# A change to a kernel

A Trainium2 kernel in raw Bass. Each change is traced through the code before it is run; then its result is given, and at the end why.

## The inputs

From the reference program:

~~~python
D_MODEL = 1024
BATCH = 1
SEQ = 512
DEPTH = 2
H_A = 8
D_A = 64
H_I = 4
D_I = 64
TOPK_MAX = 256
H_B = 4
D_B = 64
D_FF = 2816
CONV_W = 3
PLE_DIM = 256
ROPE_THETA = 10000.0
Q_BLOCK = 128
EPS = 1e-6
W_A = H_A * D_A
W_B = H_B * 2 * D_B
N_IN = W_A + D_A + D_A + H_I * D_I + D_I + H_I + 2 * (H_B * 2 * D_B) + W_B + 2 * D_MODEL
N_MEM = 256
MIX_WIDTH = D_MODEL
N_GROUPS = 4
GROUP_WIDTH = MIX_WIDTH // N_GROUPS
CONF_WIDTH = 31
HG_HEADS = 4
HG_DK = GROUP_WIDTH // HG_HEADS
HG_DV = GROUP_WIDTH // HG_HEADS
HG_CHUNK = 64
SC_WIDTH = 3
MLA_HEADS = 4
MLA_NOPE = 64
MLA_ROPE = 32
MLA_V = GROUP_WIDTH // MLA_HEADS
MLA_Q_LORA = 256
MLA_KV_LORA = 128
ROPE_BASE = 10000.0
XA_HEADS = 4
XA_HEAD_DIM = 64
D_FF_2 = -(-8 * D_MODEL // (3 * 256)) * 256
A_COLS = 2 * GROUP_WIDTH
B_COLS = 5 * GROUP_WIDTH
C_COLS = 3 * GROUP_WIDTH
D_COLS = MLA_Q_LORA + MLA_KV_LORA + MLA_ROPE
IN_COLS = A_COLS + B_COLS + C_COLS + D_COLS
_drawn_inputs = setup_inputs
def setup_inputs(seed=0):
    out = dict(first_inputs(seed))
    for name, value in second_inputs(seed + 1).items():
        if name != "x":
            out[name + "_2"] = value
    return out
def setup_inputs(seed=0):
    import zlib
    import numpy as np
    out = dict(_drawn_inputs(seed))
    spreads = {}
    factors = {'g_qa': 5.93,
     'g_ka': 5.137,
     'g_ple_norm': 3.36,
     'g_mix_2': 4.262,
     'a_dw_b_2': 6.914,
     'a_ln_g_2': 8.0,
     'a_ln_b_2': 8.0,
     'h_onorm_g_2': 8.0,
     'c_dw_b_2': 8.0,
     'm_qa_g_2': 8.0,
     'm_kva_g_2': 8.0,
     'm_qn_g_2': 8.0,
     'm_kn_g_2': 8.0,
     'g_branch_2': 7.024,
     'g_xq_2': 8.0,
     'g_mem_2': 8.0,
     'x_qn_g_2': 8.0,
     'x_kn_g_2': 8.0,
     'g_ffn_2': 8.0}
    for name, (base, spread) in spreads.items():
        noise = np.random.default_rng([zlib.crc32(name.encode()), seed]).standard_normal(out[name].shape)
        drawn = base * np.exp(spread * noise) if base else spread * noise
        out[name] = __import__('jax').numpy.asarray(drawn.astype(out[name].dtype))
    for name, factor in factors.items():
        out[name] = (out[name] * factor).astype(out[name].dtype)
    return out
~~~

## The kernel

This version passes the check below. Parts that the changes do not touch are left out, as marked.

~~~python
import numpy as np
import concourse.bass as bass
from concourse import mybir
F32 = mybir.dt.float32
F32R = mybir.dt.float32r
I32 = mybir.dt.int32
U8 = mybir.dt.uint8
ALU = mybir.AluOpType
ACT = mybir.ActivationFunctionType
LOG_EXP = "natural_log_exp_and_others"
AX = mybir.AxisListType
P = 128
# ... lines 13 to 198 left out
for _n, _w in (("ident", P), ("ones", P), ("heads", P), ("rot", P), ("causal", SEQ), ("cos", SEQ), ("sin", SEQ),
               ("rot_mla", P), ("per_head", 12), ("inv", 1), ("eps", 1), ("half_pi", 1)):
    CONST.add(_n, _w)
def constants():
# ... lines 203 to 207 left out
    put("ones", 1.0)
    put("heads", np.kron(np.eye(2), np.ones((64, 64))))
# ... lines 210 to 220 left out
    put("sin", np.tile(np.sin(ang).T, (4, 1)))
# ... lines 222 to 231 left out
    put("rot_mla", np.kron(np.eye(4), rot))
    put("inv", inv2)
    put("eps", EPS)
# ... lines 235 to 265 left out
        self.sem, self.raw, self.high, self.low, self.tiles, self.total = sem, raw, high, low, tiles, len(tiles)
# ... lines 267 to 302 left out
class Norms:
    def __init__(self, sem, items, roots, banks, eps):
        self.sem, self.items, self.roots, self.banks, self.eps = sem, items, roots, banks, eps
# ... lines 306 to 312 left out
    def act(self, act, after_squares=None):
        sem, n = self.sem, 0
        def root(i):
# ... lines 316 to 320 left out
            act.activation(self.roots[i % 2][0:p, 0:w], self.banks[i % 2][0:p, 0:w], ACT.Sqrt,
                           scale=1.0 / it["features"], bias=self.eps[0:p, :]).then_inc(sem("norm_root"), 1)
# ... lines 323 to 334 left out
    def pe(self, pe):
        sem, n = self.sem, 0
        for i, it in enumerate(self.items):
# ... lines 338 to 346 left out
            pe.matmul(self.banks[i % 2][0:p, 0:w], it["ones"][0:p, 0:p], sq, start=True, stop=True).then_inc(sem("norm_summed"), 1)
# ... lines 348 to 352 left out
        sem, sq = self.sem, self.items[i]["squares"]
# ... lines 354 to 361 left out
        sem = self.sem
# ... lines 363 to 389 left out
class Prep:
    def __init__(self, sem, name, xs, gain, pairs, acc, squares):
        self.sem, self.name, self.xs, self.gain, self.pairs, self.acc, self.squares = sem, name, xs, gain, pairs, acc, squares
# ... lines 393 to 412 left out
    def total(self, pe, bank, ones, carried=False):
        if not carried:
            pe.wait_ge(self.sig("added"), KC - 1)
        pe.matmul(bank, ones, self.acc, start=True, stop=True).then_inc(self.sig("total"), 1)
    def rstd(self, act, out, bank, eps):
        act.wait_ge(self.sig("total"), 1)
        act.activation(out, bank, ACT.Ln, scale=1.0 / D, bias=eps).then_inc(self.sig("log"), 1)
        act.wait_ge(self.sig("log"), 1)
        act.activation(out, out, ACT.Exp, scale=-0.5).then_inc(self.sig("rstd"), 1)
# ... lines 422 to 424 left out
    def __init__(self, dve, sem, scores, top8, work, done=0, announced=False):
        self.dve, self.sem, self.scores, self.top8, self.work, self.done, self.steps = dve, sem, scores, top8, work, done, 0
# ... lines 427 to 450 left out
def build(nc, x_in, w1, small1, const_in, p_in, w2, small2, masks_in, mem_in, pos_in, out):
    sem = Semaphores(nc)
# ... lines 453 to 457 left out
    S = sb("slots", [P, SLOTS, SEQ])
# ... lines 459 to 465 left out
    tmp = sb("tmp", [P, 10, SEQ])
    TR = twin("tmp_r", tmp_at, [P, 10, SEQ])
    pt_at = -(-nc.sbuf_base // 32) * 32
    PT = sb("PT", [P, 2, NT, SEQ])
# ... lines 470 to 481 left out
    banks = [nc.alloc_psum_tensor(f"bank{i}", [P, SEQ], F32) for i in range(8)]
    def cst(name):
        a, b = CONST.at[name]
        return const[:, a:b]
# ... lines 486 to 491 left out
    eps = cst("eps")
# ... lines 493 to 496 left out
    def x_item(gain):
        return dict(x=xs, out=[tmp[:, c, :] for c in range(KC)], gain=gain, ones=cst("ones"), features=D,
                    squares=[tmp[:, c, :] for c in range(KC)], parts=[pair(U + c, U + KC + c) for c in range(KC)])
    def norms(items):
        return Norms(sem, items, [tmp[:, 8, :], tmp[:, 9, :]], [banks[7], banks[6]], eps)
# ... lines 502 to 530 left out
    def one(heads, maps, scale, q, k, width, bias, v, m_out, out_of, n_blocks, causal, neg_lambda=None, query_col=None, out_free=None):
        return dict(heads=heads, maps=maps, scale=scale, q=q, k=k, width=width, bias=bias, v=v, m_out=m_out, out_of=out_of, n_blocks=n_blocks,
                    causal=causal, neg_lambda=neg_lambda, query_col=query_col, out_free=out_free)
    def attention_work(*kinds, side_act=None, side_dve=None, side_pool=None, side_pe=None):
# ... lines 535 to 544 left out
        biased = kinds[0]["bias"] is not None
# ... lines 546 to 609 left out
        def run_act(act):
            for step in range(N + lag + 2):
                if step < N:
                    n = step
                    a, h, g, i = units[n]
                    for m in range(a["maps"]):
# ... lines 616 to 621 left out
                        act.activation(tmp[:, E + s % 4, 0:width(n)], src, ACT.Exp, scale=by, bias=st(0 if biased else 1, s),
# ... lines 623 to 642 left out
        def run_dve(dve):
            for step in range(N + 1):
                if step < N:
                    n = step
                    a, h, g, i = units[n]
                    for m in range(a["maps"]):
                        s = first[n] + m
                        dve.wait_ge(sem("scored"), s + 1)
                        if biased:
                            if s >= 4:
                                dve.wait_ge(sem("exp_done"), s - 3)
                            dve.tensor_tensor_reduce(tmp[:, LOGIT + s % 4, 0:width(n)], banks[s % 4][:, 0:width(n)], a["bias"](i),
# ... lines 655 to 661 left out
                            dve.tensor_scalar(st(1, s), st(0, s), -a["scale"], None, ALU.mult).then_inc(sem("neg_ready"), 1)
# ... lines 663 to 699 left out
    def attention(weights, prefetch, work, before=None, first_act=None):
# ... lines 701 to 778 left out
    def first_project(layer, weights, prep):
# ... lines 780 to 783 left out
        XG, SQ, RS, T1, T2 = 0, 2, 4, 6, 8
# ... lines 785 to 804 left out
        with nc.Block() as block:
# ... lines 806 to 810 left out
            def _(pe):
                def evacuated(j):
                    pe.wait_ge(sem("xg_ready"), j + 1)
# ... lines 814 to 819 left out
                def rotate(j):
                    evacuated(j)
                    if j >= 1:
                        pe.wait_ge(sem("sin_done"), j)
                    pe.matmul(banks[2][:, :], cst("rot"), tmp[:, XG + j % 2, :], start=True, stop=True).then_inc(sem("rotated"), 1)
# ... lines 825 to 841 left out
                for j in range(NR + 1):
# ... lines 843 to 851 left out
                    if j == 2:
                        prep.total(pe, banks[7][:, :], cst("ones"), carried=True)
                        for i in range(NT):
                            mm = pe.matmul(banks[4][:, i:i + 1], prep.acc[:, i * P:i * P + P], cst("ones")[:, 0:1], start=True, stop=True)
# ... lines 856 to 869 left out
                pe.wait_ge(sem("sin_done"), NR)
                dense(pe, weights, banks[2][:, :], u_all)
            @block.scalar
            def _(act):
                act.wait_ge(sem("load_small"), 16)
                def evac(j):
                    act.wait_ge(sem("tile_done"), tile_of(j) + 1)
                    if j >= 2:
                        act.wait_ge(sem("rotated"), j - 1)
                        act.wait_ge(sem("cos_done"), j - 1)
                    gain = rope[j][1]
                    act.activation(tmp[:, XG + j % 2, :], bank_of(j)[:, :], ACT.Copy, scale=s1(gain) if gain else 1.0).then_inc(sem("xg_ready"), 1)
# ... lines 882 to 886 left out
                def root(n):
                    act.wait_ge(sem("head_biased"), n + 1)
                    r = tmp[:, RS + n % 2, :]
                    act.activation(r, r, ACT.Ln, scale=1.0 / 64).then_inc(sem("head_log"), 1)
                    act.wait_ge(sem("head_log"), n + 1)
                    act.activation(r, r, ACT.Exp, scale=-0.5).then_inc(sem("head_rstd"), 1)
                for j in range(NR + 1):
                    if j < NR:
                        weights.split_high(act, tile_of(j) + 3)
                        if j == 3:
                            prep.rstd(act, rs[:, :], banks[7][:, :], eps)
                            act.wait_ge(sem("column_total"), 1)
                            act.activation(col[:, R_COL:R_COL + NT], banks[4][:, 0:NT], ACT.Ln, scale=1.0 / D, bias=eps).then_inc(sem("column_log"), 1)
# ... lines 900 to 929 left out
            def _(dve):
# ... lines 931 to 939 left out
                def rope_sin(j):
                    dve.wait_ge(sem("rotated"), j + 1)
                    if j >= 2:
                        dve.wait_ge(sem("sum_done"), j - 1)
                    dve.tensor_tensor(tmp[:, T2 + j % 2, :], banks[2][:, :], cst("sin"), ALU.mult).then_inc(sem("sin_done"), 1)
# ... lines 945 to 1002 left out
            def _(pool):
                for j in range(NR + 2):
                    if j < NR:
                        weights.split_low(pool, tile_of(j) + 3)
                        pool.wait_ge(sem("xg_ready"), j + 1)
# ... lines 1008 to 1010 left out
                    if 1 <= j <= NR:
                        pool.wait_ge(sem("cos_done"), j)
                        pool.wait_ge(sem("sin_done"), j)
                        if j >= 3:
                            pool.wait_ge(sem("rope_done"), j - 2)
                        pool.tensor_tensor(T3[(j - 1) % 2], tmp[:, T1 + (j - 1) % 2, :], tmp[:, T2 + (j - 1) % 2, :], ALU.add).then_inc(sem("sum_done"), 1)
# ... lines 1017 to 1037 left out
    def first_attentions(layer, weights):
# ... lines 1039 to 1049 left out
        def side_pe(pe, step, place):
            if (step, place) in halves:
                gate_half(pe, weights, *halves[step, place], tile)
            if place == "turns" and step in OB_SUM:
# ... lines 1054 to 1057 left out
                pe.matmul(banks[6][:, :], cst("ones"), low[h], start=True, stop=True).then_inc(sem("ob_sum"), 1)
            if place == "values" and step > 2 * NT + 2:
                pe.wait_ge(sem("ob_log"), 2 if step == UB + 2 else 4)
        def side_act(act, step):
# ... lines 1062 to 1065 left out
            if step - 1 in OB_SUM:
                h = OB_SUM[step - 1]
                act.wait_ge(sem("ob_sum"), h + 1)
                act.activation(high[h], banks[6][:, :], ACT.Ln, scale=1.0 / P, bias=eps).then_inc(sem("ob_log"), 1)
# ... lines 1070 to 1123 left out
    def second_angles(dve):
# ... lines 1125 to 1134 left out
        ang, turns, r = cst("cos"), padded_t[:, 3, 0:SEQ], cst("sin")
# ... lines 1136 to 1144 left out
    def first_tail(layer, weights, lead):
# ... lines 1146 to 1165 left out
        with nc.Block() as block:
# ... lines 1167 to 1175 left out
            def _(pe):
# ... lines 1177 to 1211 left out
                for s in range(2 * FC):
# ... lines 1213 to 1216 left out
                    if s == 0:
                        u2.total(pe, banks[7][:, :], cst("ones"))
                down(pe, weights, hidden1, "x_down")
                pe.wait_ge(sem("p_low"), 2)
                for half in range(2):
# ... lines 1222 to 1229 left out
                    if half == 0:
                        u3.total(pe, banks[7][:, :], cst("ones"))
# ... lines 1232 to 1239 left out
            def _(act):
# ... lines 1241 to 1261 left out
                u2.rstd(act, rs[:, :], banks[7][:, :], eps)
# ... lines 1263 to 1265 left out
                def gelu(g):
# ... lines 1267 to 1269 left out
                    act.activation(tmp[:, 4 + g % 2, :], tmp[:, 2 * (g % 2), :], ACT.Gelu_apprx_tanh, bias=s1("conv_b", g)).then_inc(sem("gelu"), 1)
                    act.wait_ge(sem("conv"), 6 * (g + 1))
                    value = tmp[:, 2 * (g % 2) + 1, :]
                    act.activation(value, value, ACT.Identity, bias=s1("conv_b", FC + g)).then_inc(sem("value"), 1)
# ... lines 1274 to 1284 left out
                for c in range(KC):
# ... lines 1286 to 1296 left out
                    if c == 4 and last:
                        act.wait_ge(sem("angle_step"), 9)
                        act.activation(cst("sin"), cst("sin"), ACT.Sin).then_inc(sem("table"), 1)
                        act.activation(cst("cos"), cst("cos"), ACT.Sin, scale=-1.0, bias=cst("half_pi")).then_inc(sem("table"), 1)
# ... lines 1301 to 1303 left out
                u3.rstd(act, rs[:, :], banks[7][:, :], eps)
# ... lines 1305 to 1407 left out
                    if g >= 2:
                        pool.wait_ge(sem("hidden_low"), g - 1)
                    pool.tensor_tensor(tmp[:, 6 + g % 2, :], tmp[:, 4 + g % 2, :], tmp[:, 2 * (g % 2) + 1, :], ALU.mult).then_inc(sem("hidden"), 1)
                weights.split_low(pool, ffn + 2 * FC + 11)
                for k in range(2):
                    pool.wait_ge(sem("p_high"), k + 1)
                    pool.tensor_tensor(P_PARTS[k][1], P_RAW[k], P_PARTS[k][0].bitcast(F32), ALU.subtract).then_inc(sem("p_low"), 1)
                weights.split_low(pool, ple + 3)
                for c in range(KC):
                    weights.split_low(pool, ple_tile(c) + 3)
                    pool.wait_ge(sem("ple_product"), c + 1)
                    pool.tensor_tensor(S[:, X + c, :], S[:, X + c, :], GATED[c % 2], ALU.add).then_inc(sem("x_added"), 1)
                weights.split_low(pool, end + 3)
        sem.stage_end()
    for layer in range(DEPTH):
        first_project(layer, weights, lead)
        first_attentions(layer, weights)
        lead = next_u(layer + 1, *((PT[:, 1, 2, :], [PT[:, 1, 3, :], tmp[:, 7, :]]) if layer + 1 < DEPTH else (tmp[:, 0, :], [tmp[:, 1, :], tmp[:, 2, :]])))
        first_tail(layer, weights, lead)
    F, Q, K, V, Q_B, K_B = 24, 28, 32, 36, 40, 44
    CQ, CKV, KR, G, GA, GB, XIN, TAP_A = 48, 50, 51, 52, 52, 54, 54, 56
    Y, SCANNED, MQ, MK, MV = 8, 40, 16, 20, 40
    LATENT = [pair(24, 27), pair(25, 14), pair(26, 15)]
    LATENT_SQ, LATENT_R = (16, 17, 18), (19, 20)
    G_MAX, G_DIF, G_EXP, G_SUM, G_INV, LOW, ONE_LOW = 0, 4, 12, 20, 24, 28, 32
    QUERY_R, EPS96 = 36, 54
    B_R, DEVIATION, KEY_R = 36, 44, (45, 46, 47, 38)
    NL = len(LEVELS)
    PAD = 15
    def second_mixer(layer, weights, prep):
        base = DEPTH * FIRST_TILES + layer * SECOND_TILES
        latent_at = base + N_PROJ2
        rows = [padded_t[:, n, PAD:PAD + SEQ] for n in range(4)]
        places = (rows[0:2] + [S[:, GA + c, :] for c in range(2)] + [S[:, F + c, :] for c in range(2)] + [S[:, F + 2 + c, ::-1] for c in range(2)]
                  + [S[:, Q + c, :] for c in range(2)] + [S[:, V + c, :] for c in range(2)] + rows[2:4]
                  + [S[:, XIN + c, :] for c in range(2)] + [S[:, GB + c, :] for c in range(2)] + [S[:, CQ + c, :] for c in range(2)]
                  + [S[:, CKV, :], S[64:96, KR, :]] + [S[:, G + c, :] for c in range(2)])
        AT_A, AT_GA, AT_Z, AT_Q, AT_V, AT_GC, AT_XIN, AT_GB, AT_CQ, AT_KR = 0, 2, 4, 8, 10, 12, 14, 16, 18, 21
        N = len(places)
        SIGN, SIGP = K, Q_B
        Vn = tmp[:, 0:4, :].rearrange("p a n -> p (a n)").rearrange("p (d b e) -> p d b e", d=2, b=NT)
        OFF = [tmp[:, 4:8, :].rearrange("p a n -> p (a n)"), wide(K)]
        K0, Q3 = tmp[:, 8, :].rearrange("p (c n) -> p c n", c=4), tmp[:, 9, :].rearrange("p (c n) -> p c n", c=4)
        PTf = PT[:, :, :, :].rearrange("p a b n -> p (a b) n")
        totals = S[:, V:V + 4, :].rearrange("p a n -> p (a n)")
# ... lines 1453 to 1459 stand in the diff
        LAST = NL + 1
        HALVES = [(lv, half) for lv in range(NL + 1) for half in range(2)]
        HALVES_AFTER = {13: 1, 14: 1, 15: 1, 16: 1, 17: 1, 18: 1, 19: 2, 20: 2, 21: 2, 22: 2, 23: 2}
        def bank_of(j):
            return banks[6 + j] if j < 2 else banks[j % 2]
        def q_of(lv):
            return Q_B if lv % 2 else Q
        def k_of(lv):
            return K if lv == 0 or lv % 2 else K_B
        def total_of(m):
            if m == 1:
                return wide(F)
            start = sum(2048 // n for n in (2, 4, 8, 16, 32, 64) if n < m)
            return totals[:, start:start + 2048 // m]
        def twos(ap, m):
            return ap.rearrange("p (n two m) -> p n two m", two=2, m=m)
        def spread(total, which, m):
            return total.rearrange("p (n two) -> p n two", two=2)[:, :, which:which + 1].to_broadcast([P, 1024 // m, m])
        def halves_after(j):
            first = sum(HALVES_AFTER.get(i, 0) for i in range(j))
            return HALVES[first:first + HALVES_AFTER.get(j, 0)]
        def copied(eng, n):
            lv, hd = n // 8, n % 8
            if lv < MASKED_LEVELS:
                eng.wait_ge(sem("mask_copied"), n + 1)
            else:
                eng.wait_ge(sem("plain_copied"), n + 1 - 8 * MASKED_LEVELS)
        with nc.Block() as block:
            @block.sync
            def _(sp):
                sp.dma_start(small[:, 0:SECOND_SMALL.n], small2[layer]).then_inc(sem("load_small"), 16)
                weights.load(sp, latent_at + 2 + RING)
            @block.tensor
            def _(pe):
                def tile(j):
                    if j >= 4:
                        pe.wait_ge(sem("evacuated"), j - 1)
                    p = 96 if j == AT_KR else P
                    dense(pe, weights, bank_of(j)[0:p, :], u_all, cols=p)
                def turn_values():
                    pe.wait_ge(sem("evacuated"), AT_V + 2)
                    pe.wait_ge(sem("reversed"), 4)
                    for n in range(4):
                        d, half = n // 2, n % 2
                        for b in range(2):
# ... lines 1505 to 1557 left out
                            mm = pe.matmul(bank[h0:h0 + 64, j * P:j * P + P], v, PTf[:, 2 * c + e, j * P:j * P + P], start=(j == 0),
                                           stop=(j == NT - 1), skip_group_check=True)
                        if w:
                            for e in range(2):
                                h0 = 64 * e
                                v = Vn[:, d, j, (c % 2) * P + h0:(c % 2) * P + h0 + 64]
                                pe.matmul(bank[h0:h0 + 64, (j + 1) * P:], v, OFF[c % 2][:, 1024 * e + at:1024 * e + at + w], start=False, stop=False,
                                          skip_group_check=True)
                            at += w
                    mm.then_inc(sem("pv_done"), 2)
                prep.total(pe, banks[5][:, :], cst("ones"), carried=True)
                for j in range(2, N):
                    tile(j)
                    if j == AT_V + 2:
                        turn_values()
                    for lv, half in halves_after(j):
                        score(lv, half)
                pe.wait_ge(sem("evacuated"), N)
                copied(pe, 8 * (NL + 1) - 1)
                pe.wait_ge(sem("far_scaled"), 8)
                off_scores(0)
                pe.wait_ge(sem("kr_gained"), 1)
                pe.matmul(banks[7][KR_ROWS, :], cst("rot_mla")[KR_ROWS, 64:96], S[KR_ROWS, KRG, :], start=True, stop=True).then_inc(sem("kr_rotated"), 1)
                for i in range(2):
                    pe.wait_ge(sem("latent_square"), 2 + i)
                    if i == 0:
                        pe.matmul(banks[0][:, :], cst("ones"), S[:, LATENT_SQ[0], :], start=True, stop=False)
                        mm = pe.matmul(banks[0][:, :], cst("ones"), S[:, LATENT_SQ[1], :], start=False, stop=True)
                    else:
                        mm = pe.matmul(banks[1][:, :], cst("ones"), S[:, LATENT_SQ[2], :], start=True, stop=True)
                    mm.then_inc(sem("latent_sum"), 1)
                for c in range(4):
                    if c + 1 < 4:
                        off_scores(c + 1)
                    scan_values(c)
                wq = weights.next(pe)
                wkv = weights.next(pe)
                pe.wait_ge(sem("scan_out"), 4)
                pe.wait_ge(sem("latent_low"), 3)
                def query_tile(n, bank):
                    for k in range(2):
                        mm = product(pe, bank[:, :], part(wq, slice(None), slice(k * 384 + n * P, k * 384 + n * P + P)), LATENT[k], k == 0, k == 1)
                    mm.then_inc(sem("projected"), 1)
                def key_tile(n):
                    product(pe, KEY_BANK[n][:, :], part(wkv, slice(None), slice(n * P, n * P + P)), LATENT[2], True, True).then_inc(sem("projected"), 1)
# ... lines 1603 to 1633 stand in the diff
                        mm = pe.matmul(banks[1][:, 4 * b:4 * b + 4], tmp[:, Q_SQ[n], b * P:b * P + P], cst("per_head")[:, 4 * n:4 * n + 4],
                                       start=(n == 0), stop=(n == 2))
                mm.then_inc(sem("query_sum"), 1)
                key_sum(2)
                key_sum(3)
                pe.wait_ge(sem("v_evac"), 2)
                pe.sem_inc(sem("tile_done"), 2)
                for c in range(2):
                    pe.wait_ge(sem("b_square"), c + 1)
                    pe.matmul(banks[5 + c][:, :], cst("heads"), PT[:, 0, c, :], start=True, stop=True).then_inc(sem("b_sum"), 1)
                for c in range(2):
                    pe.wait_ge(sem("centered_square"), c + 1)
                    mm = pe.matmul(banks[7][:, :], cst("ones"), PT[:, 0, 2 + c, :], start=(c == 0), stop=(c == 1))
                mm.then_inc(sem("var_summed"), 1)
            @block.scalar
            def _(act):
                def plain_copies(lv, half):
                    m = 2 ** (lv - 1)
                    for hd in range(4 * half, 4 * half + 4):
                        n_ = 8 * lv + hd
                        act.wait_ge(sem("a_scored"), n_ + 1)
                        copied(act, n_ - 8)
                        for r in range(0, P, 2 * m):
                            o = PTf[r:r + m, hd, :].rearrange("p (b t) -> p b t", b=NT)[:, :, r + m:r + 2 * m]
                            ins = act.activation(o, banks[2 + n_ % 4][r:r + m, :].rearrange("p (b t) -> p b t", b=NT)[:, :, r + m:r + 2 * m], ACT.Copy)
                        ins.then_inc(sem("plain_copied"), 1)
                def rest(lv):
                    m = 2 ** (lv - 2)
                    if lv >= 2:
                        act.wait_ge(sem("q_level"), lv - 1)
                        if lv >= 3:
                            act.wait_ge(sem("q_rest"), lv - 2)
                            act.wait_ge(sem("k_level"), lv - 2)
                            act.wait_ge(sem("k_rest"), lv - 2)
                        else:
                            act.wait_ge(sem("key_scaled"), 4)
                        act.wait_ge(sem("a_scored"), 8 * (lv - 1))
                        act.activation(twos(wide(q_of(lv)), m)[:, :, 0, :], twos(wide(q_of(lv - 1)), m)[:, :, 0, :], ACT.Copy).then_inc(sem("q_rest"), 1)
                        act.activation(twos(wide(k_of(lv)), m)[:, :, 1, :], twos(wide(k_of(lv - 1)), m)[:, :, 1, :], ACT.Copy).then_inc(sem("k_rest"), 1)
                prep.rstd(act, rs[:, :], banks[5][:, :], eps)
                for j in range(N):
                    weights.split_high(act, base + j + 3)
                    if j == 2:
                        act.wait_ge(sem("low_step"), 2)
                        act.activation(col[:, G_EXP:G_EXP + 8], col[:, G_DIF:G_DIF + 8], ACT.Exp).then_inc(sem("low_exp"), 1)
                    if j == AT_Z + 4:
                        act.wait_ge(sem("evacuated"), AT_Z + 4)
                        act.activation(wide(SIGP), wide(F), ACT.Sigmoid).then_inc(sem("forget_sig"), 1)
                        act.activation(wide(SIGN), wide(F), ACT.Sigmoid, scale=-1.0).then_inc(sem("forget_sig"), 1)
                    if j == AT_Z + 6:
                        for c in range(4):
                            act.wait_ge(sem("forget"), c + 1)
                            act.activation(S[:, K + c, :], S[:, K + c, :], ACT.Copy, scale=col[:, ONE_LOW + c:ONE_LOW + c + 1]).then_inc(sem("key_scaled"), 1)
                    if j == AT_V + 3:
                        for n in range(4):
                            act.wait_ge(sem("v_turned"), n + 1)
                            d, half = n // 2, n % 2
                            act.activation(Vn[:, d, 2 * half:2 * half + 2, :], banks[2 + n][:, :].rearrange("p (b e) -> p b e", b=2), ACT.Copy).then_inc(sem("v_ready"), 1)
# ... lines 1692 to 1697 left out
                            rest(lv + 1)
                        if lv >= MASKED_LEVELS:
                            plain_copies(lv, half)
                act.preload_act_table_set(LOG_EXP)
                for c, slot in enumerate((CQ, CQ + 1, CKV)):
                    act.wait_ge(sem("tile_done"), base + N)
                    act.activation(S[:, LATENT_SQ[c], :], S[:, slot, :], ACT.Square).then_inc(sem("latent_square"), 1)
                def off_copies(c):
                    act.wait_ge(sem("off_scored"), c + 1)
                    if c >= 2:
                        act.wait_ge(sem("pv_done"), 2 * (c - 1))
                    for e in range(2):
                        for second in range(2):
                            at = 1024 * e + 384 * second
                            act.activation(OFF[c % 2][:, at:at + 384], banks[2 + 2 * e + second][:, 0:384], ACT.Copy).then_inc(sem("off_ready"), 1)
                off_copies(0)
                for i, features in ((0, 256), (1, P)):
                    act.wait_ge(sem("latent_sum"), i + 1)
                    act.activation(S[:, LATENT_R[i], :], banks[i][:, :], ACT.Ln, scale=1.0 / features, bias=eps).then_inc(sem("latent_log"), 1)
                for i in range(2):
                    act.wait_ge(sem("latent_log"), i + 1)
                    act.activation(S[:, LATENT_R[i], :], S[:, LATENT_R[i], :], ACT.Exp, scale=-0.5).then_inc(sem("latent_rstd"), 1)
                off_copies(1)
                for c in range(2):
                    act.wait_ge(sem("evacuated"), N - 1 + c)
                    act.activation(S[:, G + c, :], S[:, G + c, :], ACT.Silu).then_inc(sem("silu_g"), 1)
                off_copies(2)
                act.preload_act_table_set(LOG_EXP)
                off_copies(3)
                for i, slot in enumerate((CQ, CQ + 1, CKV)):
                    act.wait_ge(sem("latent_out"), i + 1)
                    act.activation(LATENT[i][0], S[:, slot, :], ACT.Copy).then_inc(sem("latent_high"), 1)
                for c in range(4):
                    act.wait_ge(sem("pv_done"), 2 * c + 2)
                    act.activation(S[:, SCANNED + c, :], banks[(6, 7, 0, 1)[c]][:, :], ACT.Copy).then_inc(sem("scan_out"), 1)
                def key_squares(n):
                    act.wait_ge(sem("projected"), (1, 4)[n])
                    for h in (2 * n, 2 * n + 1):
                        act.activation(tmp[0:64, K_SQ + h, :], KEY_BANK[n][half_rows(h), :], ACT.Square).then_inc(sem("key_square"), 1)
                def query_nope(n):
                    act.wait_ge(sem("projected"), (3, 5)[n])
                    for h in (2 * n, 2 * n + 1):
                        r = half_rows(h)
                        act.activation(S[0:64, MQ + h, :], NOPE_BANK[n][r, :], ACT.Copy, scale=s2("qn_n")[r, :]).then_inc(sem("q_copied"), 1)
                    act.activation(tmp[:, Q_SQ[n], :], NOPE_BANK[n][:, :], ACT.Square).then_inc(sem("q_square"), 1)
# ... lines 1743 to 1749 stand in the diff
                act.wait_ge(sem("projected"), 2)
# ... lines 1751 to 1766 stand in the diff
                act.wait_ge(sem("query_sum"), 1)
                act.wait_ge(sem("eps_ready"), 1)
                act.activation(col[:, QUERY_R:QUERY_R + 16], banks[1][:, 0:16], ACT.Ln, bias=col[:, EPS96:EPS96 + 1]).then_inc(sem("query_log"), 1)
                act.wait_ge(sem("query_log"), 1)
                act.activation(col[:, QUERY_R:QUERY_R + 16], col[:, QUERY_R:QUERY_R + 16], ACT.Exp, scale=-0.5).then_inc(sem("query_rstd"), 1)
                key_root(2)
                key_root(3)
                for c in range(2):
                    act.wait_ge(sem("b_sum"), c + 1)
                    act.activation(S[:, B_R + c, :], banks[5 + c][:, :], ACT.Ln, scale=1.0 / 64, bias=eps).then_inc(sem("b_root"), 1)
                act.wait_ge(sem("var_summed"), 1)
                act.activation(S[:, DEVIATION, :], banks[7][:, :], ACT.Ln, scale=1.0 / 256, bias=eps).then_inc(sem("deviation"), 1)
            @block.vector
            def _(dve):
                gam = s2("gamma", 0, 8)
                n = [0]
                taps_done = [0]
                taps_a = [(j, c) for j in range(31) for c in range(2)]
                def link(ins):
                    n[0] += 1
                    ins.then_inc(sem("low_step"), 1)
                    dve.wait_ge(sem("low_step"), n[0])
                def evacuate(j):
                    lo, hi = (64, 96) if j == AT_KR else (0, P)
                    dve.wait_ge(sem("tile_done"), base + j + 1)
                    dve.tensor_tensor(places[j], bank_of(j)[lo:hi, :], rs[lo:hi, :], ALU.mult).then_inc(sem("evacuated"), 1)
                def tap(j, c, row0, lead, w, b, o, name):
                    src = padded_t[:, row0 + c, PAD - lead + j:PAD - lead + j + SEQ]
                    if j == 0:
                        ins = dve.tensor_scalar(o, src, s2(w, c), s2(b, c), ALU.mult, ALU.add)
                    else:
                        dve.wait_ge(sem(name), 2 * j + c - 1)
                        ins = dve.scalar_tensor_tensor(o, src, s2(w, 2 * j + c), o, ALU.mult, ALU.add)
                    ins.then_inc(sem(name), 1)
                def taps(count):
                    for j, c in taps_a[taps_done[0]:taps_done[0] + count]:
                        tap(j, c, 0, 15, "a_w", "a_b", S[:, TAP_A + c, :], "tap_a")
                    taps_done[0] += count
                def row_product(n, by, ready, count):
                    dve.wait_ge(sem(ready), count)
                    dve.wait_ge(sem("evacuated"), (AT_A, AT_A + 1, AT_GC, AT_GC + 1)[n] + 1)
                    dve.tensor_tensor(rows[n], rows[n], by, ALU.mult).then_inc(sem("rows"), 1)
                def grow_total(m):
                    if m == 2:
# ... lines 1811 to 1864 left out
                                                     ALU.mult, ALU.add).then_inc(sem("forget"), 1)
                    if j in (AT_GA + 2, AT_GA + 3):
                        c = j - AT_GA - 2
                        row_product(c, S[:, GA + c, :], "gate_a", c + 1)
                    if j in (AT_XIN, AT_XIN + 1):
                        row_product(2 + j - AT_XIN, S[:, XIN + j - AT_XIN, :], "evacuated", j + 1)
                    for lv, half in halves_after(j):
                        if half == 0:
                            if lv < NL:
                                grow_total(2 ** (lv + 1))
                            if lv >= 1:
                                key_level(lv + 1)
                        if lv < MASKED_LEVELS:
                            masked_copies(lv, half)
                    if j == AT_GA + 3:
                        dve.wait_ge(sem("rows"), 2)
                    if j >= AT_GA + 4:
                        taps(5 if j < 13 else 2 if j < 19 else 0 if j < 21 else 6)
                kt, qh = k_of(LAST), q_of(LAST)
                Dc = total_of(P)
                dve.wait_ge(sem("total_grown"), NL)
                dve.wait_ge(sem("k_level"), NL)
                dve.wait_ge(sem("k_rest"), NL)
                dve.wait_ge(sem("q_level"), LAST)
                dve.wait_ge(sem("q_rest"), NL)
                for c in range(4):
                    dve.tensor_scalar(K0[:, c, :], S[:, kt + c, 0:P], Dc[:, 4 * c + 1:4 * c + 2], None, ALU.mult).then_inc(sem("far_scaled"), 1)
                    dve.tensor_scalar(Q3[:, c, :], S[:, qh + c, 3 * P:], Dc[:, 4 * c + 2:4 * c + 3], None, ALU.mult).then_inc(sem("far_scaled"), 1)
                dve.wait_ge(sem("kr_rotated"), 1)
                dve.tensor_tensor(S[KR_ROWS, KR_T2, :], banks[7][KR_ROWS, :], cst("sin")[KR_ROWS, :], ALU.mult).then_inc(sem("kr_sin"), 1)
                for i in range(2):
                    r = S[:, LATENT_R[i], :]
                    dve.wait_ge(sem("latent_rstd"), i + 1)
                    for slot, g in (((CQ, s2("qa_g", 0)), (CQ + 1, s2("qa_g", 1))), ((CKV, s2("kva_g")),))[i]:
                        dve.scalar_tensor_tensor(S[:, slot, :], S[:, slot, :], g, r, ALU.mult, ALU.mult).then_inc(sem("latent_out"), 1)
                for i, slot in enumerate((CQ, CQ + 1, CKV)):
                    dve.wait_ge(sem("latent_high"), i + 1)
                    dve.tensor_tensor(LATENT[i][1], S[:, slot, :], LATENT[i][0].bitcast(F32), ALU.subtract).then_inc(sem("latent_low"), 1)
                for tap_j in range(3):
                    for c in range(2):
                        tap(tap_j, c, 2, 1, "c_w", "c_b", S[:, Y + 4 + c, :], "tap_c")
                for c in range(2):
                    dve.wait_ge(sem("tap_c"), 5 + c)
                    y = S[:, Y + 4 + c, :]
                    dve.tensor_tensor(y, S[:, GB + c, :], y, ALU.mult).then_inc(sem("branch_c"), 1)
# ... lines 1910 to 1921 stand in the diff
                    dve.wait_ge(sem("key_rstd"), h + 1)
                    dve.scalar_tensor_tensor(S[0:64, MK + h, :], KEY_BANK[h // 2][r, :], s2("kn_n")[r, :], S[r, KEY_R[h], :],
                                             ALU.mult, ALU.mult).then_inc(sem("key_done"), 1)
                def query_rope(h):
                    r = slice(32 * h, 32 * h + 32)
                    dve.tensor_tensor(S[KR_ROWS, MQ + h, :], tmp[r, T1, :], tmp[r, T2, :], ALU.add).then_inc(sem("query_done"), 1)
                key(0)
                dve.wait_ge(sem("cos_done"), 1)
                dve.wait_ge(sem("sin_done"), 1)
                for h in range(4):
                    query_rope(h)
                for h in range(1, 4):
                    key(h)
            @block.gpsimd
            def _(pool):
                def query_level(lv):
                    pool.wait_ge(sem("a_scored"), 8 * (lv - 1))
                    if lv == 1:
                        pool.wait_ge(sem("forget"), 4)
                        pool.wait_ge(sem("reversed"), 2)
                        pool.tensor_tensor(wide(q_of(1)), wide(Q), wide(F), ALU.mult).then_inc(sem("q_level"), 1)
                        return
                    m = 2 ** (lv - 2)
                    if lv >= 3:
                        pool.wait_ge(sem("q_rest"), lv - 2)
                        pool.wait_ge(sem("total_grown"), lv - 2)
                    pool.wait_ge(sem("q_level"), lv - 1)
                    pool.tensor_tensor(twos(wide(q_of(lv)), m)[:, :, 1, :], twos(wide(q_of(lv - 1)), m)[:, :, 1, :],
                                       spread(total_of(m), 0, m), ALU.mult).then_inc(sem("q_level"), 1)
                pool.memset(PT[:, :, :, :], 0.0).then_inc(sem("zeroed"), 1)
                for j in range(N):
                    weights.split_low(pool, base + j + 3)
                    if AT_Q <= j < AT_Q + 2 or AT_V <= j < AT_V + 2:
                        s_ = (Q + j - AT_Q) if j < AT_V else (V + j - AT_V)
                        pool.wait_ge(sem("evacuated"), j + 1)
                        pool.tensor_copy(S[:, s_ + 2, :], S[:, s_, ::-1]).then_inc(sem("reversed"), 1)
                    if j == AT_V + 2:
                        query_level(1)
                    for lv, half in halves_after(j):
                        if half == 0 and lv >= 1:
                            query_level(lv + 1)
                pool.wait_ge(sem("evacuated"), N)
                pool.wait_ge(sem("load_small"), 16)
                pool.wait_ge(sem("q_level"), LAST)
                kr, krg, kr_t1, kr_t2 = (S[KR_ROWS, n, :] for n in (KR, KRG, KR_T1, KR_T2))
# ... lines 1967 to 1973 left out
                for h in (2, 3, 0, 1):
                    if h == 0:
                        pool.wait_ge(sem("pv_done"), 6)
                    pool.tensor_tensor(tmp[KR_ROWS, K_SQ + h, :], kr, kr, ALU.mult).then_inc(sem("kr_square"), 1)
                pool.wait_ge(sem("kr_square"), 4)
                pool.wait_ge(sem("xg_ready"), 1)
                pool.tensor_tensor(tmp[:, T1, :], tmp[:, XGR, :], cst("cos"), ALU.mult).then_inc(sem("cos_done"), 1)
# ... lines 1981 to 1995 left out
    def second_attention(layer, weights, memory):
# ... lines 1997 to 2002 left out
        def side_act(act, step):
# ... lines 2004 to 2009 left out
            if step == 4 * NT + 3:
                for c in range(2):
                    act.wait_ge(sem("standard"), c + 1)
                    act.activation(S[:, Y + c, :], S[:, TAP_A + c, :], ACT.Silu, scale=s2("ln_g", c), bias=s2("ln_b", c)).then_inc(sem("branch_a"), 1)
# ... lines 2014 to 2050 left out
    def second_tail(layer, weights, memory, lead):
# ... lines 2052 to 2063 left out
        K_SQ, K_R = PT[:, 0, 0, :], PT[:, 0, 1, :]
# ... lines 2065 to 2091 left out
        with nc.Block() as block:
# ... lines 2093 to 2101 left out
            def _(pe):
                def group_sum(g):
                    if g >= 2:
                        pe.wait_ge(sem("cat_square"), 2 * g - 2)
                    for c in range(2):
                        mm = pe.matmul(banks[7 - g][:, :], cst("ones"), tmp[:, 2 * g + c, :], start=(c == 0), stop=(c == 1))
# ... lines 2108 to 2112 left out
                memory.total(pe, banks[3][:, 0:MEM], cst("ones"), carried=True)
                for i in range(2):
                    mm = pe.matmul(banks[3][:, MEM + i:MEM + i + 1], memory.acc[:, i * P:i * P + P], cst("ones")[:, 0:1], start=True, stop=True)
# ... lines 2116 to 2133 left out
                for c in range(2, KC):
                    pe.wait_ge(sem("x_mixed"), c - 1)
                    dense(pe, weights, banks[4 + c % 2][:, :], cat)
                    if c == 3:
                        pe.wait_ge(sem("key_square"), 1)
                        pe.wait_ge(sem("mem_eps"), 1)
                        pe.matmul(banks[3][:, :], cst("heads"), K_SQ, start=True, stop=True).then_inc(sem("key_sum"), 1)
# ... lines 2141 to 2151 left out
                hq.total(pe, banks[6][:, :], cst("ones"))
# ... lines 2153 to 2181 left out
                for s in range(2 * FC):
# ... lines 2183 to 2185 left out
                    if s == 1:
                        hf.total(pe, banks[6][:, :], cst("ones"))
# ... lines 2188 to 2191 left out
            def _(act):
# ... lines 2193 to 2197 left out
                for g in range(4):
                    act.wait_ge(sem("cat_summed"), g + 1)
                    r = tmp[:, 2 * g + 1, :]
                    act.activation(r, banks[7 - g][:, :], ACT.Ln, scale=1.0 / 256, bias=eps).then_inc(sem("cat_log"), 1)
                    act.wait_ge(sem("cat_log"), g + 1)
                    act.activation(r, r, ACT.Exp, scale=-0.5).then_inc(sem("cat_rstd"), 1)
                    if g == 1:
                        act.wait_ge(sem("mem_columns"), 1)
                        act.activation(col[:, MEM_R:MEM_R + 2], banks[3][:, MEM:MEM + 2], ACT.Ln, scale=1.0 / D, bias=eps).then_inc(sem("mem_column"), 1)
# ... lines 2207 to 2212 left out
                act.activation(K_SQ, banks[2][:, :], ACT.Square).then_inc(sem("key_square"), 1)
# ... lines 2214 to 2216 left out
                for c in range(KC):
# ... lines 2218 to 2221 left out
                    if c == 4:
                        act.wait_ge(sem("key_biased"), 1)
                        act.activation(K_R, K_R, ACT.Ln, scale=1.0 / 64).then_inc(sem("key_log"), 1)
                        act.wait_ge(sem("key_log"), 1)
# ... lines 2226 to 2230 left out
                for c in range(2):
                    act.wait_ge(sem("query_biased"), c + 1)
                    act.activation(tmp[:, 2 + c, :], tmp[:, 2 + c, :], ACT.Ln, scale=1.0 / 64).then_inc(sem("query_log"), 1)
# ... lines 2234 to 2253 left out
                hf.rstd(act, rs[:, :], banks[6][:, :], eps)
# ... lines 2255 to 2285 left out
            def _(dve):
# ... lines 2287 to 2306 left out
                for c in range(KC):
# ... lines 2308 to 2312 left out
                    if c == 3:
                        dve.wait_ge(sem("key_sum"), 1)
# ... lines 2315 to 2406 left out
~~~

## The check

Each version is built for the chip and then run in the instruction-level simulator with its race detector on. The run must end, and the outputs must be finite and agree with the reference within bounds. A version can fail by a data race, a semaphore race, a deadlock, NaN or inf, wrong values, a read of memory that it has not written, or a refusal by the build. The simulator fills memory that was never written with NaN and refuses most reads of bytes that still belong to an earlier tile.

## Change 1, to the kernel above

~~~diff
--- before.py
+++ after.py
@@ -1453,7 +1453,7 @@
         KR_ROWS = slice(64, 96)
         KRG, KR_T1, KR_T2 = 21, 22, 23
         Q_SQ, XGR, T1, T2, K_SQ = (0, 1, 2), 3, 4, 5, 6
-        NOPE_BANK, KEY_BANK, SUM_BANK = (banks[0], banks[4]), (banks[2], banks[3]), (banks[0], banks[4])
+        NOPE_BANK, KEY_BANK, SUM_BANK = (banks[0], banks[4]), (banks[2], banks[3]), (banks[7], banks[0], banks[0], banks[4])
         def half_rows(h):
             return slice(64 * (h % 2), 64 * (h % 2) + 64)
         MASKED_LEVELS = 5
@@ -1603,31 +1603,34 @@
                 def key_sum(h):
                     pe.wait_ge(sem("kr_square"), 4)
                     pe.wait_ge(sem("key_square"), h + 1)
-                    if h >= 2:
-                        pe.wait_ge(sem("key_log"), h - 1)
-                    pe.matmul(SUM_BANK[h % 2][:, :], cst("ones")[0:96, :], tmp[0:96, K_SQ + h, :], start=True, stop=True).then_inc(sem("key_sum"), 1)
+                    if h == 1:
+                        pe.wait_ge(sem("q_copied"), 2)
+                        pe.wait_ge(sem("q_square"), 2)
+                    if h == 2:
+                        pe.wait_ge(sem("key_log"), 2)
+                    if h == 3:
+                        pe.wait_ge(sem("q_copied"), 4)
+                        pe.wait_ge(sem("q_square"), 3)
+                    pe.matmul(SUM_BANK[h][:, :], cst("ones")[0:96, :], tmp[0:96, K_SQ + h, :], start=True, stop=True).then_inc(sem("key_sum"), 1)
                 key_tile(0)
                 query_tile(2, banks[1])
                 query_tile(0, NOPE_BANK[0])
+                key_sum(0)
                 key_tile(1)
                 query_tile(1, NOPE_BANK[1])
+                key_sum(1)
                 for i in range(NT):
                     mm = product(pe, banks[5 + i // 2][:, (i % 2) * 256:(i % 2) * 256 + 256], part(LATENT[2], slice(None), slice(i * P, i * P + P)),
                                  part(wkv, slice(None), slice(256, 512)), True, True)
                 mm.then_inc(sem("v_projected"), 1)
+                pe.wait_ge(sem("xg_ready"), 1)
+                pe.wait_ge(sem("q_square"), 1)
+                pe.matmul(banks[1][:, :], cst("rot_mla"), tmp[:, XGR, :], start=True, stop=True).then_inc(sem("rotated"), 1)
+                pe.wait_ge(sem("key_log"), 1)
                 for c in range(2):
                     pe.wait_ge(sem("tap_a"), 61 + c)
                     mm = pe.matmul(banks[7][:, :], cst("ones"), S[:, TAP_A + c, :], start=(c == 0), stop=(c == 1))
                 mm.then_inc(sem("mean_summed"), 1)
-                pe.wait_ge(sem("xg_ready"), 1)
-                pe.wait_ge(sem("q_square"), 1)
-                pe.matmul(banks[1][:, :], cst("rot_mla"), tmp[:, XGR, :], start=True, stop=True).then_inc(sem("rotated"), 1)
-                pe.wait_ge(sem("q_copied"), 2)
-                pe.wait_ge(sem("q_square"), 2)
-                key_sum(0)
-                pe.wait_ge(sem("q_copied"), 4)
-                pe.wait_ge(sem("q_square"), 3)
-                key_sum(1)
                 pe.wait_ge(sem("sin_done"), 1)
                 for b in range(NT):
                     for n in range(3):
@@ -1743,7 +1746,7 @@
                 def key_root(h):
                     r = S[:, KEY_R[h], :]
                     act.wait_ge(sem("key_sum"), h + 1)
-                    act.activation(r, SUM_BANK[h % 2][:, :], ACT.Ln, scale=1.0 / 96, bias=eps).then_inc(sem("key_log"), 1)
+                    act.activation(r, SUM_BANK[h][:, :], ACT.Ln, scale=1.0 / 96, bias=eps).then_inc(sem("key_log"), 1)
                     act.wait_ge(sem("key_log"), h + 1)
                     act.activation(r, r, ACT.Exp, scale=-0.5).then_inc(sem("key_rstd"), 1)
                 key_squares(0)
@@ -1751,16 +1754,16 @@
                 act.activation(tmp[:, XGR, :], banks[1][:, :], ACT.Copy, scale=s2("qn_r")).then_inc(sem("xg_ready"), 1)
                 act.activation(tmp[:, Q_SQ[2], :], banks[1][:, :], ACT.Square).then_inc(sem("q_square"), 1)
                 query_nope(0)
+                key_root(0)
+                key_squares(1)
                 query_nope(1)
-                key_squares(1)
-                key_root(0)
+                key_root(1)
                 for c in range(2):
                     act.wait_ge(sem("both"), c + 1)
                     act.activation(PT[:, 0, c, :], S[:, Y + 2 + c, :], ACT.Square).then_inc(sem("b_square"), 1)
                 act.wait_ge(sem("v_projected"), 1)
                 for n in range(2):
                     act.activation(S[:, MV + n, :], banks[5 + n][:, :], ACT.Copy).then_inc(sem("v_evac"), 1)
-                key_root(1)
                 for c in range(2):
                     act.wait_ge(sem("centered"), c + 1)
                     act.activation(PT[:, 0, 2 + c, :], S[:, TAP_A + c, :], ACT.Square).then_inc(sem("centered_square"), 1)
@@ -1910,12 +1913,12 @@
                 for c in range(2):
                     dve.wait_ge(sem("scan_out"), 3 + c)
                     dve.tensor_tensor(S[:, Y + 2 + c, :], S[:, SCANNED + c, :], S[:, SCANNED + 2 + c, ::-1], ALU.add).then_inc(sem("both"), 1)
+                dve.wait_ge(sem("rotated"), 1)
+                dve.tensor_tensor(tmp[:, T2, :], banks[1][:, :], cst("sin"), ALU.mult).then_inc(sem("sin_done"), 1)
                 dve.wait_ge(sem("mean_summed"), 1)
                 for c in range(2):
                     a = S[:, TAP_A + c, :]
                     dve.scalar_tensor_tensor(a, banks[7][:, :], -1.0 / 256, a, ALU.mult, ALU.add).then_inc(sem("centered"), 1)
-                dve.wait_ge(sem("rotated"), 1)
-                dve.tensor_tensor(tmp[:, T2, :], banks[1][:, :], cst("sin"), ALU.mult).then_inc(sem("sin_done"), 1)
                 assert taps_done[0] >= len(taps_a)
                 def key(h):
                     r = half_rows(h)
~~~

### Trace

1. The hunks in order.
   - Hunk 1: `SUM_BANK` becomes four entries, banks 7, 0, 0, 4, for h = 0..3.
   - Hunk 2 (PE): `key_sum(0)` moves before `key_tile(1)`, and `key_sum(1)` moves after `query_tile(1)`. The `rotated` matmul (bank 1) moves ahead of the mean matmuls (bank 7), and the mean gains a wait on `key_log` 1. The waits on `q_copied`/`q_square` move into `key_sum`.
   - Hunk 3 (ACT): `key_root` reads `SUM_BANK[h]`.
   - Hunk 4 (ACT): the order becomes `query_nope(0)`, `key_root(0)`, `key_squares(1)`, `query_nope(1)`, `key_root(1)`, with `key_root(1)` now before the `both` squares.
   - Hunk 5 (DVE): the `T2` product with `sin_done` moves before the `mean_summed` wait and the two `centered` instructions.

2. `projected` counts. PE issues key_tile(0)=1, query_tile(2)=2, query_tile(0)=3, key_tile(1)=4, query_tile(1)=5. ACT waits for 1, 2, 3, then 4 in `key_squares(1)`, then 5 in `query_nope(1)`. The new ACT order is ascending and matches the PE order.

3. Can `key_sum(0)` deadlock ahead of `key_tile(1)`? It needs `kr_square` 4 and `key_square` 1. `key_square` 1 needs `projected` 1, already issued. The visible `kr_square` wait is `pv_done` 6, also already issued; Pool waits for `xg_ready` only afterwards. Pool lines 1967 to 1973 are left out, but the printed PE work on bank 7 for `kr_rotated` stands well before. ACT `key_root(0)` needs `key_sum` 1, which PE issues before key_tile(1), so no cycle forms there.

4. Is bank 7 free for `key_sum(0)`? Its former content is the scan output of c = 1, read by ACT into `SCANNED`. PE has passed `pe.wait_ge(sem("scan_out"), 4)`. That closes it.

5. Bank 0 for `key_sum(1)`: query_tile(0) filled it, and ACT reads it in three instructions of `query_nope(0)`, giving `q_copied` 2 and `q_square` 2. Both are awaited under `h == 1`. `key_sum(2)` reuses bank 0 and waits for `key_log` 2, the Ln of `key_root(1)`. `key_sum(3)` uses bank 4, read by `query_nope(1)`, and waits for `q_copied` 4 and `q_square` 3. All are ordered. ACT `key_root(1)` needs `key_sum` 2, whose conditions are `key_square` 2 and the counts of `query_nope(0)`, all earlier on ACT.

6. Bank 1: query_tile(2) is read by ACT for `XGR` and `Q_SQ[2]`. The matmul of `rotated` waits for `xg_ready` 1 and `q_square` 1. DVE reads it for `T2`, and the query sums into bank 1 wait for `sin_done` 1. The order holds.

7. Early writes. `T2` is tmp 5, inside `OFF[0]` (tmp 4 to 7). DVE has waited for `scan_out` 4 in the `both` loop, and that follows `pv_done` 8 on ACT. `KEY_R` slots 45 and 46 overlay `K_B`; their scan readers finished before `projected` moved. Both are safe.

8. Bank 7, key sum to mean: the mean matmul with start=True overwrites what `key_root(0)` reads. `pe.wait_ge(sem("key_log"), 1)` lies between, so that reuse is closed.

9. Bank 7, mean to variance. DVE runs two `centered` instructions, c = 0 and c = 1, and each reads all of `banks[7]`. The next writer is the PE variance matmul: `pe.wait_ge(sem("centered_square"), c + 1)` followed by `pe.matmul(banks[7][:, :], ...)`. At c = 0 the wait is for 1. ACT gives that value after `act.wait_ge(sem("centered"), 1)`, so it shows only that the first DVE read is done. Question: what makes PE wait for the second read?

10. In the version before, `sin_done` was raised by a DVE instruction issued after both `centered` ones. PE waited for `sin_done` 1 before the query sums, so the second read was behind it: VectorE's queue is strict FIFO, as the Trainium skill's page "PSUM — Partial Sum Buffer" states. Now the `T2` instruction comes first, and `sin_done` 1 says nothing about `centered`.

11. The remaining PE waits between the mean and the variance matmul:
   - `key_sum(2)`: `kr_square` 4, `key_square` 3, `key_log` 2. `key_log` 2 now comes from ACT before the `both` squares.
   - `key_sum(3)`: `kr_square` 4, `key_square` 4, `q_copied` 4, `q_square` 3.
   - `v_evac` 2, raised by ACT before it waits for `centered`.
   - `b_square` 1 and 2, resting on `both`, which DVE issues before `centered`.
   - `centered_square` 1, resting on `centered` 1.

   None implies `centered` 2. The c = 1 wait for `centered_square` 2 would imply it, but it stands after the first write.

12. Times: DVE starts `centered` c = 1 about when ACT starts the c = 0 square. By the Trainium skill's page "ScalarE: Activation LUTs", an ACTIVATE of 512 columns with immediate operands takes about 186 + 427 = 613 ns. The fp32 two-tensor formula of "VectorE: DVE Perf Modes" gives (512+151)/0.96, about 691 ns, for a similar DVE instruction. Overlap is therefore plausible in actual timing, besides being unordered. The accesses cover the same bank and all four quadrants, PE write against DVE read.

13. Other places. `b_sum` banks 5 and 6 follow `v_evac` 2. `query_rope` waits for `cos_done` and `sin_done` as before. The mean still waits for `tap_a` 61 and 62. Operands are legal: fp32 matmuls into one full bank, 96 contraction rows. No added wait lacks its producer, and every semaphore named has one incrementing engine in the printed lines.

14. Weighing: the reordered sums and roots are closed, no deadlock appears, and values should hold if the timing is kind. The one fault is the lost ordering through `sin_done`, which leaves the variance matmul's first write to bank 7 unordered with the second `centered` read. A race detector should be expected to report it as a PSUM data race. The residual doubt is whether the detector reports this pair.

Verdict before the run: it fails with a data race (chance of passing: 7 in 100).

### Result

The version failed with a data race.

~~~text
RaceCondition: Single-core race (core 0)
READ(tmp) without proper synchronization with prior op WRITE(tmp) which is Activation instruction #1193, but this READ is only synchronized with Activation instructions through #1187.
Prior Instruction I-17804 : ACT Activation out=[dt.float32@tmp_set+512:[[5120, 128], [1, 512]]] in=[dt.float32@bank4_set:[[512, 128], [1, 512]], 0, 1, 0] func=ActivationFunctionType.Square  update:S[stage_31]++1
Current Instruction I-17447 :  PE Matmult out=[dt.float32@bank1_set:[[512, 128], [1, 4]]] in=[dt.float32@const_set+2180:[[2191, 128], [1, 4]], dt.float32@tmp_set+512:[[5120, 128], [1, 128]]] start_tensor_calc=False stop_tensor_calc=False tile_size=(128, 128) tile_position=(0, 0) 
~~~

## Trying a fix

The reader is PE's query-sum matmul into bank 1. Its operand tmp_set+512 is tmp slot 1, Q_SQ[1]; the writer, ACT #1193, squares bank 4 in query_nope(1), raising q_square to 3. Counts 1 and 2 cover only slots 2 and 0. Hunk 2 moved `q_square` 3 under `h == 3`; key_sum(3) follows the sums, so PE has awaited only 2. ACT #1187 is merely how far this read is synchronized.

The wait must precede the sums; beside `sin_done` it leaves both early key sums where the change put them.

Separately, step 9's bank 7 fault stands: the variance matmul can overwrite the mean before the second centering read. PE needs `centered` 2 there; the message does not show this one.

~~~diff
--- before.py
+++ after.py
@@ -1632,4 +1632,5 @@
                     mm = pe.matmul(banks[7][:, :], cst("ones"), S[:, TAP_A + c, :], start=(c == 0), stop=(c == 1))
                 mm.then_inc(sem("mean_summed"), 1)
+                pe.wait_ge(sem("q_square"), 3)
                 pe.wait_ge(sem("sin_done"), 1)
                 for b in range(NT):
@@ -1646,4 +1647,5 @@
                     pe.matmul(banks[5 + c][:, :], cst("heads"), PT[:, 0, c, :], start=True, stop=True).then_inc(sem("b_sum"), 1)
                 for c in range(2):
+                    pe.wait_ge(sem("centered"), 2)
                     pe.wait_ge(sem("centered_square"), c + 1)
                     mm = pe.matmul(banks[7][:, :], cst("ones"), PT[:, 0, 2 + c, :], start=(c == 0), stop=(c == 1))
~~~

The third square now precedes every query sum, and both centering reads precede the variance write. Neither wait closes a cycle: query_nope(1) needs `projected` 5 and key_root(0), both supplied by earlier PE work, and DVE needs only `rotated` and `mean_summed` before centering. Each wait asks for the final count of its semaphore, so no uncounted increment follows. The main remaining risk is another ordering through left-out lines; the printed reuses of banks 0, 1, 4 and 7 are covered. Chance of passing: 90 in 100.

The patched version passed the check.

The pass confirms that the two waits together suffice in the simulator; the patched version was not run on a chip. Each wait supplies a missing order. No run tried the `q_square` wait without the `centered` wait, so the necessity of the `centered` wait rests on the code. The patch gives up only starting the first query sum (b = 0, n = 0) before the third square. The forecast's "DVE needs only" is too narrow: DVE also waits for `scan_out` 4 before centering.

## Why change 1 failed

An operand written by one engine and read by another needs a wait that covers its last writer. The rule comes from the message and from the Trainium skill's page "Trainium Architecture — The Big Picture", which calls unsynchronised access by independent engines a real hazard. Before the change, PE awaited the third square ahead of `key_sum(1)`, and so ahead of the sums. A chip could sum what `tmp[:, 1, :]` held before that `Square`; whether its timing would do so is not run.

The trace in hindsight. The trace reached the outcome by a fault other than the reported one: steps 9 to 11 decided it on bank 7, while the message names a read of `tmp`. Step 14 is false in "The one fault is the lost ordering through `sin_done`": there are at least two. Step 6 checked only bank 1 under "The order holds" and passed over the sums' other operand, `tmp[:, Q_SQ[n], ...]`. Step 1 noted that the `q_copied`/`q_square` waits move, but no step asked which later readers they covered.

The bank 7 race follows from the printed lines, but no message shown reports it, so whether the detector would report it is open.

To carry over. When a reorder moves a semaphore wait later, list every instruction between its old and new places, and check each operand read or written there, SBUF as well as PSUM, for another wait that covers the earlier conflicting access. When a reorder moves an instruction that raises a semaphore earlier, check in the same way what the waits on that semaphore no longer cover.
